# A change to a kernel

A Trainium2 kernel in raw Bass. Each change is traced through the code before it is run; then its result is given, and at the end why.

## The inputs

From the reference program:

~~~python
D_MODEL = 1024
BATCH = 1
SEQ = 128
DEPTH = 2
DEC_BATCH = 1
DEC_SEQ = 512
PAST_LEN = 128
GRID_W = 64
H_A = 4
D_A = 64
H_B = 4
D_B = 128
CONV_K = 5
CHUNK = 64
H_C = 4
D_C = 128
WIN_R = 8
WIN_C = 16
N_EXPERTS = 16
D_EXPERT = 1024
EC_FACTOR = 2
Q_BLOCK = 128
ROPE_BASE = 10000.0
EPS = 1e-6
NEG = -1e30
W_A = H_A * 2 * D_A
W_B = H_B * D_B
W_C = H_C * D_C
SPLIT_SIZES = (W_A, W_A, W_A,
               W_B, W_B, W_B, W_B,
               2 * H_B, 2 * H_B,
               W_C, W_C, W_C,
               D_MODEL, D_MODEL, D_MODEL)
D_IN = 3 * W_A + 4 * W_B + 4 * H_B + 3 * W_C + 3 * D_MODEL
kernel_name = 'hybrid_diffusion_prefix_trunk_step'
_drawn_inputs = setup_inputs
def setup_inputs(seed: int = 0) -> dict:
    key = jax.random.key(seed)
    keys = iter(jax.random.split(key, 40))
    def nrm(shape, scale):
        return jax.random.normal(next(keys), shape, jnp.float32) * scale
    D = D_MODEL
    dt = jnp.exp(jax.random.uniform(next(keys), (DEPTH, 2, H_B), jnp.float32, math.log(1e-3), math.log(1e-1)))
    return {
        'x_prompt': nrm((BATCH, SEQ, D), 1.0),
        'x_sample': nrm((DEC_BATCH, DEC_SEQ, D), 1.0),
        'c': nrm((DEC_BATCH, D), 1.0),
        'cache_diff_k': nrm((DEC_BATCH, DEPTH, PAST_LEN, H_A, 2 * D_A), 1.0),
        'cache_diff_v': nrm((DEC_BATCH, DEPTH, PAST_LEN, H_A, 2 * D_A), 1.0),
        'cache_na_k': nrm((DEC_BATCH, DEPTH, PAST_LEN, H_C, D_C), 1.0),
        'cache_na_v': nrm((DEC_BATCH, DEPTH, PAST_LEN, H_C, D_C), 1.0),
        'state_delta': nrm((DEC_BATCH, DEPTH, 2, H_B, D_B, D_B), 0.1),
        'c_ctx': nrm((D,), 1.0),
        'w_ada': nrm((DEPTH, D, 6 * D), 0.5 * D ** -0.5),
        'b_ada': nrm((DEPTH, 6 * D), 0.02),
        'g_norm1': 1.0 + nrm((DEPTH, D), 0.02),
        'g_norm2': 1.0 + nrm((DEPTH, D), 0.02),
        'w_in': nrm((DEPTH, D, D_IN), D ** -0.5),
        'conv_w': nrm((DEPTH, CONV_K, 3 * W_B), CONV_K ** -0.5),
        'a_log': jnp.log(jax.random.uniform(next(keys), (DEPTH, 2, H_B), jnp.float32, 1.0, 16.0)),
        'dt_bias': jnp.log(jnp.expm1(dt)),
        'g_onorm': 1.0 + nrm((DEPTH, D_B), 0.02),
        'lam_qk': nrm((DEPTH, 4, D_A), 0.1),
        'g_subln': 1.0 + nrm((DEPTH, 2 * D_A), 0.02),
        'rpb': nrm((DEPTH, H_C, 2 * WIN_R - 1, 2 * WIN_C - 1), 0.1),
        'w_br_a': nrm((DEPTH, W_A, D), W_A ** -0.5),
        'w_br_b': nrm((DEPTH, W_B, D), W_B ** -0.5),
        'w_br_c': nrm((DEPTH, W_C, D), W_C ** -0.5),
        'w_out': nrm((DEPTH, D, D), D ** -0.5),
        'w_router': nrm((DEPTH, D, N_EXPERTS), D ** -0.5),
        'w_e_gate': nrm((DEPTH, N_EXPERTS, D, D_EXPERT), D ** -0.5),
        'w_e_up': nrm((DEPTH, N_EXPERTS, D, D_EXPERT), D ** -0.5),
        'w_e_down': nrm((DEPTH, N_EXPERTS, D_EXPERT, D), D_EXPERT ** -0.5),
        'g_final': 1.0 + nrm((D,), 0.02),
    }
def setup_inputs(seed=0):
    import zlib
    import numpy as np
    out = dict(_drawn_inputs(seed))
    spreads = {}
    factors = {'cache_na_k': 3.719,
     'cache_na_v': 3.182,
     'state_delta': 3.342,
     'g_norm2': 6.615,
     'g_onorm': 8.0,
     'g_subln': 8.0,
     'rpb': 64.0,
     'g_final': 8.555}
    for name, (base, spread) in spreads.items():
        noise = np.random.default_rng([zlib.crc32(name.encode()), seed]).standard_normal(out[name].shape)
        drawn = base * np.exp(spread * noise) if base else spread * noise
        out[name] = __import__('jax').numpy.asarray(drawn.astype(out[name].dtype))
    for name, factor in factors.items():
        out[name] = (out[name] * factor).astype(out[name].dtype)
    return out
~~~

## The kernel

This version passes the check below. Parts that the changes do not touch are left out, as marked.

~~~python
import math
from contextlib import ExitStack
import numpy as np
import concourse.bass as bass
from concourse import mybir
F32 = mybir.dt.float32
U32 = mybir.dt.uint32
ALU = mybir.AluOpType
ACT = mybir.ActivationFunctionType
AX = mybir.AxisListType.X
P = 128
D = 1024
KD = D // P
DEPTH = 2
TS, TP = 512, 128
T = TS + TP
NT = T // P
NTS = TS // P
H = 4
# ... lines 20 to 27 left out
GRID_W = 64
# ... lines 29 to 41 left out
BRANCHES = "bca"
# ... lines 43 to 74 left out
FIRST_UNITS = KD + 2
SIDE_SLOTS = [(_e, _w) for _e in range(1, NE + 1) for _w in "dm"]
PASSES = [range(0, 4), range(4, 6), range(6, 8)]
# ... lines 78 to 86 left out
XADDS = 10 + len(PASSES) * KD + 2
def side_at(slot):
    return [w for s, w in SIDE if s == slot]
def side_before(e):
    return sum(1 for s, w in SIDE if s != "rest" and s[0] < e)
assert PRE_CHUNKS % RING == 0 and NMOE % RING == 0
# ... lines 93 to 98 stand in the diff
def chunk_used(c):
    l, q = c // LAYER_CHUNKS, c % LAYER_CHUNKS
    if q < PRE_CHUNKS:
# ... lines 102 to 108 left out
for _n, _w in [("ident", P), ("tri", 2 * P), ("strict", 2 * P), ("blk16", P), ("m32", P), ("m64", P), ("m128", P),
               ("negm", GRID_W), ("cos", TS), ("sin", TS), ("eps", 1), ("fold", 2), ("iota", T)]:
# ... lines 111 to 113 left out
def constants():
# ... lines 115 to 125 left out
    col = np.arange(P)[:, None] % GRID_W
# ... lines 127 to 160 left out
    at, left, out = iter(fill_units()), 0, {}
# ... lines 162 to 181 left out
    out, at = {}, 0
# ... lines 183 to 192 left out
GROUPS = [(0, 0), (1, 3), (0, 1), (1, 2), (0, 2), (1, 1), (0, 3), (1, 0), (0, 4), (1, 4)]
NG = len(GROUPS)
ADDS = [g in ((0, 2), (1, 1), (0, 3), (1, 0), (1, 4)) for g in GROUPS]
# ... lines 196 to 202 stand in the diff
        self.nc, self.ctx = nc, ctx
    def __missing__(self, name):
# ... lines 205 to 217 left out
def build(nc, A, O):
    with ExitStack() as ctx:
        sig = Signals(nc, ctx)
        def sb(name, words):
            return ctx.enter_context(nc.sbuf_tensor(name, [P, words], F32))
        xT = sb("xT", KD * T)[:, :].rearrange("p (k t) -> p k t", k=KD)
# ... lines 224 to 239 left out
        arena = sb("arena", 26880)
# ... lines 241 to 243 left out
        ident = C("ident")
        def at(off, shape):
            n = int(np.prod(shape))
            v = arena[:, off:off + n]
            if len(shape) == 2:
                v = v.rearrange("p (a b) -> p a b", a=shape[0])
            if len(shape) == 3:
                v = v.rearrange("p (a b c) -> p a b c", a=shape[0], b=shape[1])
            return v
# ... lines 253 to 261 left out
        xflat = xT.rearrange("p k t -> p (k t)")
        stage = [xflat[:, 512 * i:512 * i + 512] for i in range(NSTAGE)]
        adarow = [at(7680, (512,)), xflat[:, 512 * NSTAGE:512 * NSTAGE + 512]]
# ... lines 265 to 268 left out
        K = [at(10240, (H, T)), xflat[:, H * T:2 * H * T].rearrange("p (h t) -> p h t", h=H)]
# ... lines 270 to 274 left out
        combx = [at(21504 + 512 * i, (NTS, P)) for i in range(2)]
# ... lines 276 to 278 left out
        rot = xflat[:, 512 * (NSTAGE + 1):512 * (NSTAGE + 1) + TS]
        osq = at(26624, (P,))
# ... lines 281 to 287 stand in the diff
        picked = [at(22528 + D * i, (D,)) for i in range(NROWS)]
        h2tok = at(15872, (NT, D))
# ... lines 290 to 301 left out
        xtok = at(0, (NT, D))
        crow = at(5120, (P,))
        ytok = at(0, (2, D))
        ps = [ctx.enter_context(nc.psum_tensor(f"unit{i}", [P, 512], F32)) for i in range(2)]
        W = [ctx.enter_context(nc.psum_tensor(f"work{i}", [P, 512], F32)) for i in range(6)]
# ... lines 307 to 309 left out
        xspill = nc.dram_tensor("x_spill", [DEPTH, P, KD * T], F32).ap()
        RPW = 2 * GRID_W - 1
        rpt = vrow[0:H * (2 * WIN_R - 1), 0:RPW]
        def h4(ap):
            return ap[:, :].rearrange("p (h c) -> p h c", h=H)
        def tile_t(t):
            return slice(t * P, (t + 1) * P)
# ... lines 317 to 332 left out
        def _(sp):
            def slot_free(c):
                if c >= RING:
                    name, value = chunk_used(c - RING)
                    sp.wait_ge(sig[name], value)
            def load(c, src, words=4096, n=512):
                slot_free(c)
                sp.dma_start(ring[:, c % RING, 0:words].rearrange("p (k n) -> p k n", n=n), src)\
                    .then_inc(sig[f"chunk{c % RING}_loaded"], 16)
            for l in range(DEPTH):
# ... lines 343 to 355 left out
                def store_plan(q):
# ... lines 357 to 360 left out
                    for j in range(5):
                        n = stage_no(name, i, j)
                        if (name, j) in ROTATED:
                            sp.wait_ge(sig["rotated"], len(ROTATED) * l + ROTATED.index((name, j)) + 1)
                        else:
                            sp.wait_ge(sig["unit_emptied"], unit_no(l, name, i, j) + 1)
# ... lines 367 to 375 left out
                def spilled(name, i=0):
                    last = stage_no(name, i, 4)
                    for d in range(NSTAGE):
                        n = (last - d + NSTAGE) // NSTAGE
                        sp.wait_ge(sig[f"stage{d}_stored"], 16 * (l * STAGED[d] + n))
                def back(dst, name, i, done):
                    sp.dma_start(dst, spill[l, (SPILLED + LATE).index((name, i))]).then_inc(sig[done], 16)
                def store_late(i):
                    to = spill[l, len(SPILLED) + i].rearrange("p (h t) -> p h t", h=H)
                    for j in range(5):
                        sp.wait_ge(sig["late_emptied"], 5 * (2 * l + i) + j + 1)
                        src, dst = lstage[i][j], to[:, j - 1, 0:TS] if j else to[:, :, TS:T]
                        sp.dma_start(dst, src if j else src.rearrange("p (h t) -> p h t", h=H))\
                            .then_inc(sig["late_stored"], 16)
                def flat(x):
                    return x.rearrange("p a b -> p (a b)")
                for q in range(8):
                    load_plan(q)
                sp.wait_ge(sig["h_scaled"], (2 * l + 1) * KD)
                sp.dma_start(xspill[l], xflat).then_inc(sig["x_moved"], 16)
# ... lines 396 to 399 left out
                sp.wait_ge(sig["state_updated"], NG * (l + 1))
                spilled("ka")
                back(flat(K[0]), "ka", 0, "k_loaded")
                back(flat(Q[0]), "qa", 0, "q_loaded")
                back(flat(aV), "va", 0, "v_loaded")
                load_plan(last + 3)
                store_plan(last)
                sp.wait_ge(sig["v_loaded"], 16 * (2 * l + 1))
                sp.dma_start(O["new_diff_v"][0, l].rearrange("t h d -> t (h d)"), aV[:, NTS, :])\
                    .then_inc(sig["new_v_stored"], 16)
                spilled(*SPILLED[-1])
                sp.wait_ge(sig["mod_ready"], 12 * (l + 1))
                back(flat(K[1]), "kc", 0, "k_loaded")
                sp.wait_ge(sig["delta_turned"], H * (l + 1))
                back(flat(Q[1]), "qc", 0, "q_loaded")
                store_late(0)
                load_plan(last + 4)
                sp.wait_ge(sig["attn_out"], NPV * (2 * l + 1))
                sp.wait_ge(sig["new_v_stored"], 16 * (2 * l + 1))
                back(flat(aV), "vc", 0, "v_loaded")
# ... lines 420 to 438 stand in the diff
                    w = A[dict(g="w_e_gate", u="w_e_up", d="w_e_down")[part[0]]][l, e].rearrange("(k p) n -> p k n", p=P)
                    half = int(part[1])
                    load(l * LAYER_CHUNKS + PRE_CHUNKS + q, w[:, 4 * half:4 * half + 4, :], n=D)
        @block.gpsimd
        def _(pool):
# ... lines 444 to 448 left out
            for l in range(DEPTH):
# ... lines 450 to 469 left out
                if l:
                    pool.wait_ge(sig["x_added"], l * XADDS)
# ... lines 472 to 485 left out
                for i, (kk, vv) in enumerate((("cache_diff_k", "cache_diff_v"), ("cache_na_k", "cache_na_v"))):
                    if i:
                        pool.wait_ge(sig["state_stored"], 32 * (l + 1))
                    pool.dma_start(ctok[i], A[kk][0, l]).then_inc(sig[f"cache{i}_loaded"], 16)
                    pool.dma_start(cval[i], A[vv][0, l]).then_inc(sig[f"cache{i}_loaded"], 16)
                pool.wait_ge(sig["rpb_padded"], 16 * (l + 1))
                for h in range(H):
# ... lines 493 to 495 left out
                    if h >= 2:
                        pool.wait_ge(sig["bias_used"], NTS * (l * H + h - 1))
                    off = (l * H + h) * (2 * WIN_R - 1) * GRID_W * RPW + GRID_W - 1
                    src = bass.AP(scr.tensor, off, [[RPW - 1, GRID_W], [GRID_W * RPW, 2 * WIN_R - 1], [1, GRID_W]])
                    for rr in range(2):
                        pool.dma_start(b[rr * GRID_W:(rr + 1) * GRID_W, rr:rr + 2 * WIN_R - 1, :], src)\
                            .then_inc(sig[f"bias{h % 2}_loaded"], 16)
                    pool.wait_ge(sig[f"bias{h % 2}_loaded"], 32 * (l * H // 2 + h // 2 + 1))
# ... lines 504 to 508 left out
                for e in range(NE):
                    if e >= NROWS:
                        pool.wait_ge(sig["rows_turned"], l * NE + e - NROWS + 1)
                    pool.indirect_dma_start(picked[e % NROWS][0:SL, :], None, h2rows[l],
                                            bass.IndirectOffsetOnAxis(token[:, e:e + 1], 0))\
                        .then_inc(sig[f"rows{e % NROWS}_loaded"], 16)
        @block.tensor
        def _(pe):
            mm = nc.tensor.matmul
            tr = nc.tensor.transpose
            unit = [0]
            def begin(n):
                if n >= 2:
                    pe.wait_ge(sig["unit_emptied"], n - 1)
                return ps[n % 2]
# ... lines 524 to 526 left out
            def used(ins):
                ins.then_inc(sig["unit_computed"], 1)
            def project(l, name, i, src, kk=KD, wait=None):
                c = chunk_no(l, name, i)
                w = chunk_in(c)
                bank = begin(unit_no(l, name, i))
# ... lines 533 to 539 left out
                for m in range(4):
                    bank = begin(unit_no(l, name, i, 1 + m))
# ... lines 542 to 545 left out
            def ada(l, a):
                w = chunk_in(chunk_no(l, "ada", a))
                big = begin(unit_no(l, "ada", a))
# ... lines 549 to 556 left out
            def fold(l, a):
                pe.wait_ge(sig["unit_emptied"], unit_no(l, "ada", a, 1))
                if l or a:
                    pe.wait_ge(sig["mod_ready"], 12 * l + a)
                for m in range(4):
                    last = mm(W[5][:, 2 * m:2 * m + 2], adarow[a >= 4][:, tile_t(m)], C("fold"), start=True, stop=True)
                last.then_inc(sig["ada_folded"], 1)
                yield
# ... lines 565 to 568 left out
            def modulate(l, a):
                for _ in ada(l, a):
                    pass
                if a:
                    for _ in fold(l, a - 1):
                        pass
            def fill_rows(l, name, i):
                w = chunk_in(chunk_no(l, name, i))
                bank = begin(unit_no(l, name, i))
# ... lines 578 to 585 left out
                for m in range(4):
                    bank = begin(unit_no(l, name, i, 1 + m))
# ... lines 588 to 593 left out
            def fill_tokens(l, name, i):
                w = chunk_in(chunk_no(l, name, i))
                for t in range(NT):
                    big = begin(unit_no(l, name, i, t))
# ... lines 598 to 620 left out
            def filler(l):
                for name, i in FILL:
                    if name == "ada":
                        yield from ada(l, i)
                    elif name == "fold":
                        yield from fold(l, i)
                    elif kind_of(name) == "tm":
# ... lines 628 to 630 left out
            def norm_sum(n, k):
                pe.wait_ge(sig["squared"], n * KD + k + 1)
                mm(W[0][:, :], ones[:, :], sqb[:, k % 2, 0:TS], start=k == 0, stop=k == KD - 1)
# ... lines 634 to 663 stand in the diff
                def fill(gap):
                    for _ in range(GAPS[gap]):
                        next(fills, None)
# ... lines 667 to 810 left out
                for br in range(2):
# ... lines 812 to 827 left out
                    def scores(i):
# ... lines 829 to 838 left out
                        else:
# ... lines 840 to 846 left out
                            if br == 0:
                                mm(s[1][:, :], q[1], k[1], start=True, stop=True)
                                pe.wait_ge(sig["ctx_scored"], H * NTS * l + i)
# ... lines 850 to 865 left out
                    def weigh(h):
# ... lines 867 to 873 left out
                        else:
                            pe.wait_ge(sig["probs_copied"], NA * nb + 1 + NTS * (h + 1))
# ... lines 876 to 899 left out
                def sub_sums():
# ... lines 901 to 904 left out
                    last.then_inc(sig["sub_summed"], 1)
                for s in BRANCHES:
                    for half in range(2):
                        if s == "a" and half == 0:
                            pe.wait_ge(sig["sub_scaled"], H * (l + 1))
# ... lines 910 to 916 stand in the diff
                    for m in range(4):
                        for k in range(KD):
# ... lines 919 to 924 stand in the diff
                            last = mm(bank[:, :], w[:, k, m * P:(m + 1) * P], merged[:, k, 0:TS],
                                      start=k == 0, stop=k == KD - 1)
                        used(last)
                        if half or m:
                            norm_sum(2 * l + 1, 4 * half + m - 1)
                norm_sum(2 * l + 1, KD - 1)
# ... lines 931 to 936 left out
                for t in range(NT):
                    last = tr(W[0][:, NE * t:NE * t + NE], affT[0:NE, tile_t(t)], ident[0:NE, 0:NE])
                last.then_inc(sig["logits_computed"], 1)
                pe.wait_ge(sig["aff_ready"], l + 1)
                for t in range(NTS):
                    tr(W[3][0:NE, tile_t(t)], aff[:, t, :], ident)
                tr(W[4][0:NE, 0:TP], aff[:, NTS, :], ident).then_inc(sig["aff_turned"], 1)
# ... lines 944 to 952 left out
                tr(W[0][0:SL, 0:NE], slot[0:NE, 0:SL], ident[0:NE, 0:NE]).then_inc(sig["slot_turned"], 1)
# ... lines 954 to 963 left out
                def turn_rows(e):
                    b = e % NROWS
                    pe.wait_ge(sig[f"rows{b}_loaded"], 16 * (l * len(range(b, NE, NROWS)) + e // NROWS + 1))
# ... lines 967 to 983 left out
                def side_free(n):
                    if n:
                        pe.wait_ge(sig["x_added"], XADDS * l + 10 + n)
                def expert_chunk(e, part):
# ... lines 988 to 991 left out
                    big, low = dict(g=(ps[0], W[3]), u=(ps[1], W[4]), d=(W[2], W[5]))[kind]
# ... lines 993 to 1059 left out
                for k in range(KD):
                    if k >= 1:
                        pe.wait_ge(sig["x_added"], XADDS * (l + 1) - KD + k - 1)
# ... lines 1063 to 1071 left out
            pe.wait_ge(sig["h_scaled"], (2 * DEPTH + 1) * KD)
# ... lines 1073 to 1081 left out
        def _(act):
            a_ = nc.scalar.activation
            ch = Chain(act, sig["act_chain"])
            eps = C("eps")
            act.dma_start(xtok[:, 0:NTS, :], A["x_sample"][0].rearrange("(t p) d -> p t d", p=P))\
                .then_inc(sig["x_loaded"], 16)
            act.dma_start(xtok[:, NTS, :], A["x_prompt"][0]).then_inc(sig["x_loaded"], 16)
# ... lines 1089 to 1091 left out
            def emptied(ins):
                ins.then_inc(sig["unit_emptied"], 1)
            def copy_context(n, dst, f=ACT.Copy):
                emptied(a_(dst, h4(unit(n)), f))
            def copy_unit(n, dst, f=ACT.Copy):
                emptied(a_(dst, unit(n)[:, :], f))
            def ada(l, a):
                n = unit_no(l, "ada", a)
                big = unit(n)
                emptied(a_(adarow[a >= 4], big[:, :], ACT.Copy))
            def fold(l, a):
                act.wait_ge(sig["ada_folded"], 12 * l + a + 1)
                a_(mod[:, 4 * a:4 * a + 4, :], W[5][:, 0:8].rearrange("p (m g) -> p m g", g=2), ACT.Copy)\
                    .then_inc(sig["mod_ready"], 1)
            def square(n, k):
                if k >= 2:
                    act.wait_ge(sig["square_summed"], n * KD + k - 1)
                a_(sqb[:, k % 2, :], xT[:, k, :], ACT.Square).then_inc(sig["squared"], 1)
            def root(n):
                act.wait_ge(sig["square_summed"], (n + 1) * KD)
                act.wait_ge(sig["consts_loaded"], 16)
                a_(rt[:, 0, 0:TS], W[0][:, :], ACT.Sqrt, bias=eps, scale=1.0 / D)
# ... lines 1114 to 1129 stand in the diff
                ada(l, a)
            def shift(n, base):
                for k in range(KD):
                    act.wait_ge(sig["h_scaled"], n * KD + k + 1)
                    for g, cols in GRP:
                        last = a_(hT[:, k, cols], hT[:, k, cols], ACT.Identity, bias=mod[:, base + k, g:g + 1])
# ... lines 1136 to 1151 stand in the diff
                        if name == "fold":
                            fold(l, i)
                            continue
                        if name == "ada":
                            act.wait_ge(sig["x_moved"], 16 * (2 * l + 1))
                            ada(l, i)
                            continue
                        n = stage_no(name, i, j)
                        if n < NSTAGE:
                            act.wait_ge(sig["x_moved"], 16 * (2 * l + 1))
                        else:
                            act.wait_ge(sig[f"stage{n % NSTAGE}_stored"], 16 * (l * STAGED[n % NSTAGE] + n // NSTAGE))
                        copy_unit(unit_no(l, name, i, j), stage[n % NSTAGE])
# ... lines 1165 to 1186 left out
                a_(gt2_, gt2_, ACT.Ln, bias=1.0).then_inc(sig["dt_log"], 1)
# ... lines 1188 to 1209 left out
                a_(rt[:, 1, TS:T], W[3][:, 0:TP], ACT.Sqrt, bias=eps).then_inc(sig["qk_rooted"], 1)
# ... lines 1211 to 1224 left out
                for i, (d, t) in enumerate(GROUPS):
                    n = NG * l + i
                    act.wait_ge(sig["gdiff_ready"], n + 1)
                    a_(gE, gE, ACT.Exp, scale=-1.0).then_inc(sig["decay_ready"], 1)
# ... lines 1229 to 1235 left out
                    a_(gLT, h4(W[0]), ACT.Copy).then_inc(sig["lt_ready"], 1)
# ... lines 1237 to 1239 left out
                    a_(gD2, h4(W[1]), ACT.Copy).then_inc(sig["powers_copied"], 1)
                    drain((i, 2))
                    act.wait_ge(sig["powers_computed"], 3 * n + 2)
                    a_(gD4, h4(W[1]), ACT.Copy).then_inc(sig["powers_copied"], 1)
                    drain((i, 3))
                    act.wait_ge(sig["powers_computed"], 3 * n + 3)
                    a_(gD2T, h4(W[1]), ACT.Copy).then_inc(sig["powers_copied"], 1)
# ... lines 1247 to 1249 left out
                    a_(gD, h4(W[1]), ACT.Copy).then_inc(sig["s0_ready"], 1)
                    drain((i, 6))
                    for s in range(3):
                        act.wait_ge(sig["merge_computed"], 2 * (3 * n + s) + 1)
                        a_(gD2, h4(W[2]), ACT.Copy).then_inc(sig["y_ready"], 1)
# ... lines 1255 to 1257 left out
                    a_(gDT, h4(W[1]), ACT.Copy, scale=-1.0).then_inc(sig["w_ready"], 1)
                    drain((i, 13))
                    act.wait_ge(sig["vnew_computed"], n + 1)
                    a_(gD4, h4(W[0]), ACT.Copy).then_inc(sig["vnew_ready"], 1)
# ... lines 1262 to 1265 left out
                a_(orms, orms, ACT.Sqrt, bias=eps, scale=1.0 / P).then_inc(sig["o_rooted"], 1)
                for d in range(2):
                    act.wait_ge(sig["state_updated"], NG * (l + 1))
                    act.dma_start(O["new_state_delta"][0, l, d].rearrange("h k v -> k h v"), state[2 + d])\
                        .then_inc(sig["state_stored"], 16)
                drain(("o", 4))
# ... lines 1272 to 1279 stand in the diff
                    nb = 2 * l + br
                    act.wait_ge(sig["keys_turned"], nb + 1)
                    a_(ckT, h4(W[3]), ACT.Copy)
# ... lines 1283 to 1288 left out
                    def exps(i):
# ... lines 1290 to 1295 left out
                        if h < 0:
                            for g in range(H):
                                for c in range(2 - br):
                                    j = 2 * g + c
                                    last = a_(prob[p][:, c, tile_t(g)], s[c][:, tile_t(g)], ACT.Exp,
                                              bias=nmp[:, j:j + 1], scale=0.125 if br == 0 else P ** -0.5,
                                              accum_out=rsp[:, j:j + 1])
                        elif br == 0:
                            for c in range(2):
                                a_(prob[p][:, c, 0:TS], s[c][:, :], ACT.Exp, bias=nm[p][:, c:c + 1], scale=0.125,
                                   accum_out=rs[p][:, c:c + 1])
                                last = a_(prob[p][:, c, TS:T], s[2][:, tile_t(c)], ACT.Exp, bias=nm[p][:, c:c + 1],
                                          scale=0.125, accum_out=rs[p][:, 2 + c:3 + c])
# ... lines 1309 to 1312 left out
                    def copy_probs(i):
                        h, qt = AUNITS[i]
                        act.wait_ge(sig["probs_turned"], NA * nb + i + 1)
                        if h < 0:
                            a_(aT[:, NTS, :], ps[0][:, :], ACT.Copy).then_inc(sig["probs_copied"], 1)
# ... lines 1318 to 1320 left out
                        a_(aT[:, 0:NTS, tile_t(qt)], h4(ps[0]), ACT.Copy).then_inc(sig["probs_copied"], 1)
                        if qt == NTS - 1:
                            act.wait_ge(sig["ctx_turned"], H * nb + h + 1)
                            a_(aT[:, NTS, :], ps[1][:, :], ACT.Copy).then_inc(sig["ctx_copied"], 1)
                    def copy_out(h):
                        act.wait_ge(sig["pv_computed"], NPV * nb + h + 2)
                        out = oaT if br == 0 else ocT
                        if h < 0:
                            a_(out[:, :, TS:T], h4(ps[1]), ACT.Copy).then_inc(sig["attn_out"], 1)
                        else:
                            a_(out[:, h, 0:TS], ps[1][:, :], ACT.Copy).then_inc(sig["attn_out"], 1)
                    def copy_late(j):
                        act.wait_ge(sig["late_computed"], 5 * nb + j + 1)
                        a_(lstage[br][j], ps[1][:, :], ACT.Copy).then_inc(sig["late_emptied"], 1)
                    exps(0)
                    exps(1)
                    if br:
                        act.wait_ge(sig["late_stored"], 16 * (5 * nb))
# ... lines 1339 to 1341 left out
                    for i in range(NA):
                        if i == 0:
                            copy_late(0)
                        if i and AUNITS[i - 1][1] >= NTS - 1:
# ... lines 1346 to 1356 left out
                for h in range(H):
                    a_(sq1[:, h, :], oaT[:, h, :], ACT.Square).then_inc(sig["sub_squared"], 1)
# ... lines 1359 to 1378 stand in the diff
                    if half:
                        act.wait_ge(sig["x_added"], v)
                    bank = unit(n)
                    for k in range(4):
                        last = a_(xtmpp[:, k, :], bank[:, tile_t(k)], ACT.Copy,
                                  scale=mod[:, gbase + 4 * half + k, 1:2])
                    emptied(last)
                    for k in range(4):
                        emptied(a_(xtmp[:, k % 2, :], unit(n + 1 + k)[:, :], ACT.Copy,
                                   scale=mod[:, gbase + 4 * half + k, 0:1]))
                        act.wait_ge(sig["x_added"], v + 2 + k)
                        square(2 * l + 1, 4 * half + k)
                for half in range(2):
                    gate_units("wo", half, 0, half, XADDS * l + 5 * half, 16)
                root(2 * l + 1)
                shift(2 * l + 1, 24)
                a_(stat[:, 95:96], eps, ACT.Exp)
# ... lines 1396 to 1446 left out
            for n in range(2 * NT):
# ... lines 1448 to 1452 left out
                if half:
                    act.wait_ge(sig["y_copied"], n + 1)
                    dst = O["y_sample"][0, tile_t(t), :] if t < NTS else O["y_prompt"][0]
# ... lines 1456 to 1458 left out
            act.wait_ge(sig["new_k_stored"], 32 * DEPTH)
            act.wait_ge(sig["new_v_stored"], 32 * DEPTH)
            act.wait_ge(sig["state_stored"], 32 * DEPTH)
            act.wait_ge(sig["rpb_padded"], 16 * DEPTH)
        @block.vector
        def _(dve):
            v_ = nc.vector
            ch = Chain(dve, sig["vec_chain"])
            TT, TSC, STT = v_.tensor_tensor, v_.tensor_scalar, v_.scalar_tensor_tensor
            def cols4(x, w=P):
# ... lines 1469 to 1477 stand in the diff
                    last.then_inc(sig["h_scaled"], 1)
            def keep_vectors(l):
# ... lines 1480 to 1490 stand in the diff
                ch.link(TT(mod[:, 0:16, :], mod[:, 0:16, :],
                           vcol[:, 0:16].unsqueeze(2).to_broadcast([P, 16, 2]), ALU.add))
                ch.link(STT(amod[:, 0], mod[:, 8:16, :], 1.0, vcol[:, V_G1:V_G1 + 8].unsqueeze(2).to_broadcast([P, KD, 2]),
                            ALU.add, ALU.mult))
                norm_scale(2 * l, lambda k, g: amod[:, 0, k, g:g + 1])
# ... lines 1496 to 1502 left out
                for i, s in enumerate(("qb", "kb", "vb")):
                    for h in range(H):
                        m = H * i + h
                        dve.wait_ge(sig["unit_emptied"], unit_no(l, s, 0, 1 + h) + 1)
# ... lines 1507 to 1540 left out
                def rotate(hook):
                    for (name, j), part in ROTATIONS[hook]:
                        n = len(ROTATED) * l + ROTATED.index((name, j))
                        x = stage[stage_no(name, 0, j) % NSTAGE]
                        if part == 0:
                            dve.wait_ge(sig["unit_emptied"], unit_no(l, name, 0, j) + 1)
# ... lines 1547 to 1646 left out
                for br in range(2):
# ... lines 1648 to 1658 left out
                    def maxima(i):
# ... lines 1660 to 1663 left out
                        if h < 0:
# ... lines 1665 to 1668 left out
                            scale = -0.125 if br == 0 else -P ** -0.5
# ... lines 1670 to 1734 left out
                def scale_sub(h):
                    if h == 0:
                        dve.wait_ge(sig["sub_rooted"], l + 1)
                        ch.link(TSC(vcol[:, V_GS:V_GS + 1], vcol[:, V_GS:V_GS + 1], 1.0 - lam0, None, ALU.mult))
                    ch.link(v_.reciprocal(rt1[:, h, :], rt1[:, h, :]))
                    STT(oaT[:, h, :], oaT[:, h, :], vcol[:, V_GS:V_GS + 1], rt1[:, h, :], ALU.mult, ALU.mult)\
                        .then_inc(sig["sub_scaled"], 1)
                dve.wait_ge(sig["late_stored"], 160 * (l + 1))
                for b in range(3):
                    for half in range(2):
                        def merge(dst, gate, prod):
                            if b == 0:
                                TT(dst, gate, prod, ALU.mult).then_inc(sig["merged_ready"], 1)
                            else:
                                ch.link(TT(prod, gate, prod, ALU.mult))
                                TT(dst, dst, prod, ALU.add).then_inc(sig["merged_ready"], 1)
# ... lines 1751 to 1760 stand in the diff
                    dve.wait_ge(sig["unit_emptied"], n + 1)
                    x = xT[:, 4 * half:4 * half + 4, :]
                    TT(x[:, :, TS:T], x[:, :, TS:T], xtmpp, ALU.add).then_inc(sig["x_added"], 1)
                    for k in range(4):
                        dve.wait_ge(sig["unit_emptied"], n + 2 + k)
                        TT(x[:, k, 0:TS], x[:, k, 0:TS], xtmp[:, k % 2, :], ALU.add).then_inc(sig["x_added"], 1)
                dve.wait_ge(sig["x_moved"], 16 * (2 * l + 2))
                for half in range(2):
# ... lines 1769 to 1774 stand in the diff
                ch.mark(v_.memset(best[0:NE, SL:SL + 16], 0.0))
                ch.link(v_.memset(slot[0:NE, SL:SL + 16], 0.0))
# ... lines 1777 to 1829 left out
                def add_scattered(n, bank, k):
                    dve.wait_ge(sig["scatter_computed"], (XADDS - 10) * l + n + 1)
                    if n >= KD:
                        dve.wait_ge(sig["x_added"], XADDS * l + 10 + (n - KD if n < 2 * KD else KD + k) + 1)
                    x = xT[:, k, 0:TS]
                    STT(x, bank[:, :], mod[:, 40 + k, 0:1], x, ALU.mult, ALU.add).then_inc(sig["x_added"], 1)
# ... lines 1836 to 1846 left out
                if l + 1 < DEPTH:
                    keep_vectors(l + 1)
                for half in range(2):
                    dve.wait_ge(sig["scatter_computed"], (XADDS - 10) * l + 2 * KD + half + 1)
                    for k in range(4):
                        x = xT[:, 4 * half + k, TS:T]
                        last = STT(x, W[3 + half][:, tile_t(k)], mod[:, 40 + 4 * half + k, 1:2], x, ALU.mult, ALU.add)
                    last.then_inc(sig["x_added"], 1)
# ... lines 1855 to 1860 stand in the diff
         ("new_na_v", (1, DEPTH, TP, H, P)), ("new_state_delta", (1, DEPTH, 2, H, P, P))]
def kernel(**inputs):
# ... lines 1863 to 1875 left out
~~~

## The check

Each version is built for the chip and then run in the instruction-level simulator with its race detector on. The run must end, and the outputs must be finite and agree with the reference within bounds. A version can fail by a data race, a semaphore race, a deadlock, NaN or inf, wrong values, a read of memory that it has not written, or a refusal by the build. The simulator fills memory that was never written with NaN and refuses most reads of bytes that still belong to an earlier tile.

## Change 1, to the kernel above

~~~diff
--- before.py
+++ after.py
@@ -93,6 +93,8 @@
 def moe_no(l, e, part):
     return l * NMOE + MOE_AT[e, part]
 def unit_no(l, name, i=0, j=0):
+    if l == 0 and name == "ada" and i < 4:
+        return (i if i < 3 else 3 + FIRST_UNITS) + j
     return FIRST_UNITS + l * LAYER_UNITS + UNIT_AT[name, i] + j
 def chunk_no(l, name, i=0):
     return l * LAYER_CHUNKS + CHUNK_AT[name, i]
@@ -196,7 +198,7 @@
 AUNITS = [(-1, NTS)] + [(h, qt) for h in range(H) for qt in range(NTS)]
 NA = len(AUNITS)
 NPV = 1 + H
-SUB_AT = [(0, 1, 0), (0, 1, 2), (1, 0, 0), (1, 0, 2)]
+SUB_AT = [(0, 1, 2), (1, 0, 0), (1, 0, 2), (1, 1, 0)]
 class Signals(dict):
     def __init__(self, nc, ctx):
         super().__init__()
@@ -281,7 +283,7 @@
         sq1, rt1 = at(19968, (H, T)), at(22528, (H, T))
         merged = at(7680, (KD, T))
         lstage = [[xflat[:, 512 * j:512 * j + 512] for j in range(5)], [at(10240 + 512 * j, (512,)) for j in range(5)]]
-        gsig = [at(12800, (4, T)), at(17408, (4, T))]
+        gsig = [xflat[:, 0:4 * T].rearrange("p (k t) -> p k t", k=4)] + [at((17408, 12800)[i % 2], (4, T)) for i in range(5)]
         brs, brsp = at(15360, (2, TS)), at(16384, (H, TP))
         xtmp, xtmpp = at(0, (2, TS)), at(2 * TS, (H, TP))
         XE = [at(20992 + KD * (SLS + SLOTP) * i, (KD, SLS + SLOTP)) for i in range(2)]
@@ -420,19 +422,21 @@
                 sp.wait_ge(sig["v_loaded"], 16 * (2 * l + 2))
                 sp.dma_start(O["new_na_v"][0, l].rearrange("t h d -> t (h d)"), aV[:, NTS, :])\
                     .then_inc(sig["new_v_stored"], 16)
+                sp.wait_ge(sig["late_stored"], 80 * (2 * l + 1))
+                back(flat(gsig[0]), "g" + BRANCHES[0], 0, "gate0_loaded")
                 store_late(1)
                 load_plan(last + 5)
                 sp.wait_ge(sig["attn_out"], NPV * (2 * l + 2))
                 sp.wait_ge(sig["new_v_stored"], 16 * (2 * l + 2))
-                for g in range(2):
-                    back(flat(gsig[g]), "g" + BRANCHES[0], g, f"gate{g}_loaded")
-                sp.dma_start(xflat, xspill[l]).then_inc(sig["x_moved"], 16)
+                back(flat(gsig[1]), "g" + BRANCHES[0], 1, "gate1_loaded")
                 for g in range(2, 6):
                     load_plan(last + 4 + g)
                     sp.wait_ge(sig["merged_ready"], 5 * (6 * l + g - 1))
                     if g == 2:
                         sp.wait_ge(sig["late_stored"], 160 * (l + 1))
-                    back(flat(gsig[g % 2]), "g" + BRANCHES[g // 2], g % 2, f"gate{g % 2}_loaded")
+                    back(flat(gsig[g]), "g" + BRANCHES[g // 2], g % 2, f"gate{g % 2}_loaded")
+                    if g == 2:
+                        sp.dma_start(xflat, xspill[l]).then_inc(sig["x_moved"], 16)
                 for q in range(last + 10, PRE_CHUNKS):
                     load_plan(q)
                 for q, (e, part) in enumerate(MOE):
@@ -634,30 +638,32 @@
                 mm(W[1][:, 0:TP], ones[:, :], sqb[:, k % 2, TS:T], start=k == 0, stop=k == KD - 1)\
                     .then_inc(sig["square_summed"], 1)
             pe.wait_ge(sig["consts_loaded"], 16)
-            pe.wait_ge(sig["x_loaded"], 32)
-            for k in range(KD):
-                big = begin(k)
-                for t in range(NTS):
-                    last = tr(big[:, tile_t(t)], xtok[:, t, tile_t(k)], ident)
-                used(last)
-            for half in range(2):
-                big = begin(KD + half)
-                for k in range(4):
-                    last = tr(big[:, tile_t(k)], xtok[:, NTS, tile_t(4 * half + k)], ident)
-                used(last)
             pe.wait_ge(sig["cond_silu"], 1)
             pe.wait_ge(sig["cond_loaded"], 48)
             tr(W[0][:, 0:24], crow[0:24, :], ident[0:24, 0:24]).then_inc(sig["cond_turned"], 1)
             pe.wait_ge(sig["cond_ready"], 1)
+            for a in range(3):
+                modulate(0, a)
+            pe.wait_ge(sig["x_loaded"], 32)
+            for half in range(2):
+                big = begin(3 + half)
+                for k in range(4):
+                    last = tr(big[:, tile_t(k)], xtok[:, NTS, tile_t(4 * half + k)], ident)
+                used(last)
+            for k in range(KD):
+                big = begin(5 + k)
+                for t in range(NTS):
+                    last = tr(big[:, tile_t(t)], xtok[:, t, tile_t(k)], ident)
+                used(last)
+                if k:
+                    norm_sum(0, k - 1)
+            norm_sum(0, KD - 1)
             for l in range(DEPTH):
                 if l == 0:
                     turn_vectors(0)
-                    for a in range(4):
-                        modulate(0, a)
+                    modulate(0, 3)
                     for _ in fold(0, 3):
                         pass
-                    for k in range(KD):
-                        norm_sum(0, k)
                 for i, s in enumerate(("qb", "kb", "vb", "zb")):
                     project(l, s, 0, hT, wait=(lambda k: (sig["h_ready"], 2 * l * KD + k + 1)) if i == 0 else None)
                 fills = filler(l)
@@ -910,7 +916,7 @@
                         project(l, "br" + s, half, dict(a=oaT, b=obT, c=ocT)[s], kk=H)
                         if s == BRANCHES[0] and half == 0:
                             sub_sums()
-                pe.wait_ge(sig["merged_ready"], 30 * (l + 1))
+                pe.wait_ge(sig["merged_ready"], 30 * l + 26)
                 for half in range(2):
                     w = chunk_in(chunk_no(l, "wo", half))
                     bank = begin(unit_no(l, "wo", half))
@@ -919,6 +925,7 @@
                             last = mm(bank[:, tile_t(m)], w[:, k, m * P:(m + 1) * P], merged[:, k, TS:T],
                                       start=k == 0, stop=k == KD - 1)
                     used(last)
+                    pe.wait_ge(sig["merged_ready"], 30 * (l + 1))
                     for m in range(4):
                         bank = begin(unit_no(l, "wo", half, 1 + m))
                         for k in range(KD):
@@ -1114,16 +1121,13 @@
                 a_(rt[:, 0, TS:T], W[1][:, 0:TP], ACT.Sqrt, bias=eps, scale=1.0 / D).then_inc(sig["rooted"], 1)
             def norm(l):
                 for k in range(KD):
-                    if l:
-                        act.wait_ge(sig["x_added"], XADDS * l - KD + k + 1)
-                    elif k == 0:
-                        act.wait_ge(sig["unit_emptied"], FIRST_UNITS)
+                    act.wait_ge(sig["x_added"], XADDS * l - KD + k + 1)
                     square(2 * l, k)
-                    if l and k % 2 and l < DEPTH:
+                    if k % 2 and l < DEPTH:
                         modulate(l, k // 2)
-                if l and l < DEPTH:
+                root(2 * l)
+                if l < DEPTH:
                     fold(l, 3)
-                root(2 * l)
             def modulate(l, a):
                 if a:
                     fold(l, a - 1)
@@ -1136,16 +1140,18 @@
                     last.then_inc(sig["h_ready"], 1)
             act.wait_ge(sig["cond_loaded"], 48)
             a_(crow[0:16, :], crow[0:16, :], ACT.Silu).then_inc(sig["cond_silu"], 1)
+            for a in range(3):
+                modulate(0, a)
+            for half in range(2):
+                copy_context(3 + half, xT[:, 4 * half:4 * half + 4, TS:T])
             for k in range(KD):
-                copy_unit(k, xT[:, k, 0:TS])
-            for half in range(2):
-                copy_context(KD + half, xT[:, 4 * half:4 * half + 4, TS:T])
+                copy_unit(5 + k, xT[:, k, 0:TS])
+                act.wait_ge(sig["unit_emptied"], 6 + k)
+                square(0, k)
+            root(0)
+            modulate(0, 3)
+            fold(0, 3)
             for l in range(DEPTH):
-                if l == 0:
-                    for a in range(4):
-                        modulate(0, a)
-                    fold(0, 3)
-                    norm(0)
                 shift(2 * l, 0)
                 def drain(gap):
                     for name, i, j in DRAINS[gap]:
@@ -1272,8 +1278,6 @@
                 for h in range(H):
                     drain(("o", h))
                 drain("rest")
-                act.wait_ge(sig["delta_turned"], H * (l + 1))
-                act.wait_ge(sig["state_stored"], 32 * (l + 1))
                 act.wait_ge(sig["lam_dots"], l + 1)
                 a_(lam4[:, 2:4], lam4[:, 0:2], ACT.Exp).then_inc(sig["lam_exp"], 1)
                 for br in range(2):
@@ -1359,20 +1363,21 @@
                 for b, s in enumerate(BRANCHES):
                     for half in range(2):
                         g = 2 * b + half
-                        act.wait_ge(sig[f"gate{half}_loaded"], 16 * (3 * l + b + 1))
-                        a_(gsig[half], gsig[half], ACT.Sigmoid).then_inc(sig["gate_ready"], 1)
                         if g:
                             act.wait_ge(sig["merged_ready"], 5 * (6 * l + g - 1) + 1)
                         copy_context(unit_no(l, "br" + s, half), brsp)
+                        act.wait_ge(sig[f"gate{half}_loaded"], 16 * (3 * l + b + 1))
+                        a_(gsig[g], gsig[g], ACT.Sigmoid).then_inc(sig["gate_ready"], 1)
                         for m in range(4):
                             if g or m >= 2:
                                 act.wait_ge(sig["merged_ready"], 5 * (6 * l + g) + (m if m >= 2 else m - 1))
                             copy_unit(unit_no(l, "br" + s, half, 1 + m), brs[:, m % 2, :])
-                        if g == 0:
-                            act.wait_ge(sig["sub_summed"], l + 1)
-                            for h in range(H):
-                                a_(rt1[:, h, 0:TS], W[h][:, :], ACT.Sqrt, bias=eps, scale=1.0 / P)
-                            a_(rt1[:, :, TS:T], h4(W[4]), ACT.Sqrt, bias=eps, scale=1.0 / P).then_inc(sig["sub_rooted"], 1)
+                            if g == 1 and m == 1:
+                                act.wait_ge(sig["sub_summed"], l + 1)
+                                for h in range(H):
+                                    a_(rt1[:, h, 0:TS], W[h][:, :], ACT.Sqrt, bias=eps, scale=1.0 / P)
+                                a_(rt1[:, :, TS:T], h4(W[4]), ACT.Sqrt, bias=eps, scale=1.0 / P)\
+                                    .then_inc(sig["sub_rooted"], 1)
                 act.wait_ge(sig["mod2_ready"], l + 1)
                 def gate_units(name, i, j, half, v, gbase):
                     n = unit_no(l, name, i, j)
@@ -1469,9 +1474,10 @@
                 return x.unsqueeze(2).to_broadcast([P, H, w])
             def heads(m):
                 return m.unsqueeze(1).to_broadcast([P, H, P])
-            def norm_scale(n, col):
+            def norm_root(n):
                 dve.wait_ge(sig["rooted"], n + 1)
                 ch.link(v_.reciprocal(rt[:, 0, :], rt[:, 0, :]))
+            def norm_scale(n, col):
                 for k in range(KD):
                     for g, cols in GRP:
                         last = STT(hT[:, k, cols], xT[:, k, cols], col(k, g), rt[:, 0, cols], ALU.mult, ALU.mult)
@@ -1480,11 +1486,14 @@
                 dve.wait_ge(sig["vectors_turned"], l + 1)
                 ch.link(v_.tensor_copy(vcol[:, :], W[0 if l else 2][:, 0:V_ROWS]))
             v_.memset(ones[:, :], 1.0)
+            for bank in ps:
+                v_.memset(bank[:, :], 0.0)
             dve.wait_ge(sig["cond_turned"], 1)
             v_.tensor_copy(ccol[:, :], W[0][:, 0:24]).then_inc(sig["cond_ready"], 1)
             dve.wait_ge(sig["consts_loaded"], 16)
             for l in range(DEPTH):
                 lam0 = 0.8 - 0.6 * math.exp(-0.3 * l)
+                norm_root(2 * l)
                 if l == 0:
                     keep_vectors(0)
                 dve.wait_ge(sig["mod_ready"], 12 * l + 4)
@@ -1751,10 +1760,10 @@
                         n = unit_no(l, "br" + BRANCHES[b], half)
                         dve.wait_ge(sig["gate_ready"], 6 * l + 2 * b + half + 1)
                         dve.wait_ge(sig["unit_emptied"], n + 1)
-                        merge(merged[:, 4 * half:4 * half + 4, TS:T], gsig[half][:, :, TS:T], brsp)
+                        merge(merged[:, 4 * half:4 * half + 4, TS:T], gsig[2 * b + half][:, :, TS:T], brsp)
                         for m in range(4):
                             dve.wait_ge(sig["unit_emptied"], n + 2 + m)
-                            merge(merged[:, 4 * half + m, 0:TS], gsig[half][:, m, 0:TS], brs[:, m % 2, :])
+                            merge(merged[:, 4 * half + m, 0:TS], gsig[2 * b + half][:, m, 0:TS], brs[:, m % 2, :])
                             if (b, half, m) in SUB_AT:
                                 scale_sub(SUB_AT.index((b, half, m)))
                 def add_x(n, half):
@@ -1769,6 +1778,7 @@
                     add_x(unit_no(l, "wo", half), half)
                 dve.wait_ge(sig["mod2_ready"], l + 1)
                 dve.wait_ge(sig["x_added"], XADDS * l + 10)
+                norm_root(2 * l + 1)
                 norm_scale(2 * l + 1, lambda k, g: amod[:, 1, k, g:g + 1])
                 for b in range(2):
                     ch.mark(v_.memset(picked[b][SLS:SLS + SLOTP, :], 0.0))
@@ -1855,6 +1865,7 @@
                 for k in range(KD):
                     add_scattered(2 * KD + 2 + k, W[2 + 2 * (k % 2)], k)
                 dve.wait_ge(sig["x_added"], XADDS * (l + 1))
+            norm_root(2 * DEPTH)
             norm_scale(2 * DEPTH, lambda k, g: ccol[:, 16 + k:17 + k])
 _OUTS = [("y_prompt", (1, TP, D)), ("y_sample", (1, TS, D)), ("new_diff_k", (1, DEPTH, TP, H, P)),
          ("new_diff_v", (1, DEPTH, TP, H, P)), ("new_na_k", (1, DEPTH, TP, H, P)),
~~~

### Trace

**Step 1, the hunks in order.**
- `unit_no`: layer 0 ada 0..2 become units 0..2, ada 3 becomes 13.
- `SUB_AT`: the four `scale_sub` calls shift later.
- `gsig`: six entries, [0] in `xflat` words 0..2560, the rest alternating 17408 and 12800.
- sync queue: gate 0 is loaded before `store_late(1)`; the x reload moves into g == 2.
- tensor prologue: ada 0..2 first, then context units 3, 4, x units 5..12 with `norm_sum` between.
- tensor wo: wait 26, then 30, on `merged_ready`.
- scalar `norm`: the l == 0 path goes, `root` precedes `fold(l, 3)`.
- scalar prologue: reordered to match the tensor queue.
- scalar: waits on `delta_turned` and `state_stored` removed.
- scalar gates: context copy before sigmoid; sub roots move to g = 1, m = 1.
- vector: `norm_root` split off, two memsets of `ps`, `gsig[2 * b + half]`.

**Step 2, unit numbers.** `FIRST_UNITS` is 10. Units are ada 0, 1, 2; context 3, 4; x 5..12; ada 3 = 3 + 10 = 13. The sequence 0..13 has no hole. The tensor queue emits modulate(0,0..2), `begin(3 + half)`, `begin(5 + k)`, then modulate(0,3); the scalar queue empties in the same order. `UNIT_AT` is left out, but ada 0..3 took the first four places after the x units before, so the next unit is still 14.

**Step 3, prologue deadlock?** The tensor queue runs ada0, ada1, fold0, ada2, fold1. fold0 waits `unit_emptied` >= unit_no(0,"ada",0,1) = 1, met by the scalar ada0. The scalar queue waits `ada_folded` >= 1, copies W[5], then does ada1. fold1 waits 2 and `mod_ready` >= 1, both produced by then. `begin(3)` needs 2 and `begin(12)` needs 11. fold2 waits 3 and `mod_ready` >= 2; it comes after the norm sums, and the scalar fold2 comes after `root(0)`. fold3 waits 14, and unit 13 gives exactly 14.

**Step 4, squares in the prologue.** `square(0, k)` follows `wait_ge(unit_emptied, 6 + k)`, so unit 5 + k has landed; the context units precede it. square 2 waits `square_summed` >= 1. The tensor queue does `norm_sum(0, 0)` after unit 6, needing `squared` >= 1, which follows unit 5. At k = 7 `norm_sum(0, 6)` needs squared 7, whose square waits for sum 5 (k = 4 summed), already given. The last `norm_sum(0, 7)` needs 8, and `root(0)` waits 8. No cycle forms.

**Step 5, first contents of the `ps` banks.** Does `ada` write all 128 partitions? Its lines are left out, yet the scalar queue copies `big[:, :]` and fold multiplies all partitions. If it does not, the scalar copy would read memory that was never written. The new `v_.memset(bank[:, :], 0.0)` fills both banks. The tensor queue reaches unit 0 only after `cond_ready`, carried by a later vector copy; the Trainium skill's PSUM page calls the vector queue strict FIFO. A VectorE fp32 write to PSUM is legal. Unit 2 and unit 13 find finite leftovers.

**Step 6, memory in the prologue.** `xtok` is 0..5120, `crow` ends at 5248, `adarow[0]` is 7680..8192, so the earlier ada copies clear the live tokens. W[0] carries the condition vectors until `cond_ready`, which precedes every norm sum. `sqb` is declared in left-out lines; whether it shares bytes with `xtok` is not visible. W[2] for the layer 0 vectors is untouched by the sums in W[0] and W[1].

**Step 7, root before fold at layer 1.** Can `root(2)` starve? The tensor fold 3 needs the ada 3 unit emptied and `mod_ready` 12 + 3. Both come from the scalar `modulate(1, 3)`, before `root`. Either tensor order of fold and last sum proceeds. On the vector side `norm_root(2 * l)` waits `rooted`, then the reciprocal is linked before the modulation links and the scaling. Each of the three norms has its own root call: 2l, 2l + 1, 2 * DEPTH.

**Step 8, gate 0 in `xflat`.** `gsig[0]` is words 0..2560. `lstage[0]` holds the same words; the queue waits `late_stored` >= 80 * (2l + 1). Layer 0 has issued only 5 stores = 80, and `store_late(1)` comes after, so the count is exact and no later store can fill it. `K[1]` is 2560..5120, adjacent and disjoint. `adarow[1]` has finished, by `mod_ready` 12(l+1). The stages were covered by `spilled(*SPILLED[-1])`. Homes of `aT`, `prob` and the bias tiles are left out.

**Step 9, x reload.** At g == 2 the wait is `merged_ready` >= 5 * (6l + 1), so all five merges of g = 0 have read `gsig[0]`. `attn_out` NPV(2l+2) passed earlier, freeing `K[1]`. Readers of x wait `x_moved` 16(2l+2) before `add_x`.

**Step 10, remaining gate buffers.** g = 2 goes to 12800..15360, unused by g = 0 and 1; `lstage[1]` ends at 12800. g = 3 goes to 17408 after `merged_ready` 10, when g = 1 is merged. g = 4 waits 15, freeing g = 2; g = 5 waits 20, freeing g = 3. `brs` 15360..16384 and `brsp` to 16896 stay clear. The gate semaphores each get three loads per layer, and the wait 16 * (3l + b + 1) matches; the next load starts only after the previous gate was used.

**Step 11, sub norm.** The scalar roots run at g = 1 after m = 1. The vector queue first needs `sub_rooted` at (0,1,2), after unit m = 2 is emptied, itself later on the scalar queue. m = 2 waits 5 * 1 + 2 = 7, reached by the vector m = 0 merge. The four `scale_sub` calls end at (1,1,0), before branch b = 2, where the tensor queue waits `sub_scaled` H(l+1). W[0..4] is rewritten only in wo. Nothing cycles.

**Step 12, wo split.** Merges per layer: b = 2, half 0 gives 21..25, and half 1 context gives 26. At 26 every `merged[:, k, TS:T]` is final. The remaining vector writes touch 0:TS only. The full 30 is awaited before m = 0. `xtmpp` at 1024..1536 is written only after the context unit, which follows every branch projection on the tensor queue.

**Step 13, removed waits.** What did `delta_turned` and `state_stored` guard? The scalar queue next writes `lam4`, then `ckT` after `keys_turned`, then `prob` and `aT`. `delta_turned` can be implied by tensor order if the tensor queue waits for it before the keys; those lines are left out. `state_stored` is still awaited by gpsimd before cache 1 and at the end, yet nothing printed makes branch 0 scalar writes wait for it. Whether `state[2 + d]` shares bytes with those outputs is not visible.

**Step 14, weighing.** Every printed count, range and order agrees. The riskiest new access is the gate 0 load into `xflat` during the second branch, closed for its known user by the `late_stored` 80 * (2l + 1) wait. The main doubt is a data race: the dropped `state_stored` wait, or a hidden alias in `xflat` or with `sqb`. The forecast is a pass.

Verdict before the run: it passes the check (chance of passing: 76 in 100).

### Result

The version passed the check. It also gave the right result on a Trainium2 chip.

## Why change 1 passed

A near version failed with a data race:

~~~text
RaceCondition: Single-core race (core 0)
WRITE(arena) without proper synchronization with prior op READ(arena) which is PE instruction #18, but this WRITE is only synchronized with PE instructions through #9.
Prior Instruction I-1173 :  PE Matmult wait:S[unit_emptied]>=0 out=[dt.float32@work5_set:[[512, 128], [1, 2]]] in=[dt.float32@cst_set+2241:[[2243, 128], [1, 2]], dt.float32@arena_set+7680:[[26880, 128], [1, 128]]] start_tensor_calc=True stop_tensor_calc=True tile_size=(128, 128) tile_position=(0, 0) 
[cut]
~~~

From that version to this one:

~~~diff
--- before.py
+++ after.py
@@ -95,5 +95,5 @@
 def unit_no(l, name, i=0, j=0):
     if l == 0 and name == "ada" and i < 4:
-        return i if i < 3 else 3 + FIRST_UNITS
+        return (i if i < 3 else 3 + FIRST_UNITS) + j
     return FIRST_UNITS + l * LAYER_UNITS + UNIT_AT[name, i] + j
 def chunk_no(l, name, i=0):
~~~

The change breaks most easily in the new numbers of the early ada units. `fold` waits on `unit_emptied` for `unit_no(l, "ada", a, 1)`, where `j` = 1 turns a unit number into a count. The new branch returns `(i if i < 3 else 3 + FIRST_UNITS) + j`, so the four waits are 1, 2, 3 and 14. Each requires the scalar copy of that ada unit into `adarow` to be done.

The near version dropped `j`. Its wait for ada 0 was therefore 0, which the message prints as `S[unit_emptied]>=0`, on a matmul that reads arena+7680 and writes W[5]. Nothing then placed that read after `a_(adarow[a >= 4], big[:, :], ACT.Copy)`. The message does not name the writer. It is likely this copy for ada 0: with one transpose and eight matmuls per ada unit (inferred, as those lines are left out), its unit ends at PE #9, and the first fold matmul is #18.

Overwriting is also ordered: the scalar `fold` waits for `ada_folded` before the next ada copy. The rule comes from the code and the message: a read on one engine of another engine's write needs a wait that only the completed write can meet.

The trace in hindsight. The forecast was right. Step 3 decided it: it recounted the fold waits as 1 for ada 0 and 14 for ada 3, with `mod_ready` between, though it framed them as a deadlock test and step 14 named gate 0 as the riskiest access.
Step 11 is false in "W[0..4] is rewritten only in wo": the printed wo sums write W[0] and W[1], while W[3] and W[4] are next written in print by the router's `tr(W[3][0:NE, tile_t(t)]` and `tr(W[4][0:NE, 0:TP]`.
Step 2 inferred the order in `UNIT_AT`; steps 5, 6, 8 and 13 left hidden lines open. The pass settles, for the simulator, the doubts about `sqb`, about hidden users of `xflat` and about the dropped `state_stored` wait; the chip's right result shows no harm there.

To carry over. When a special case is added to a function that numbers work units, check that every argument still enters the result, and recount each wait that uses it as a completed count; a value of 0 orders nothing.
